# A change to a kernel

A Trainium2 kernel in raw Bass. Each change is traced through the code before it is run; then its result is given, and at the end why.

## The inputs

From the reference program:

~~~python
D_MODEL = 1024
BATCH = 1
SEQ = 1024
DEPTH = 1
DEC_BATCH = 8
DEC_SEQ = 4
PAST_LEN = 8192
PAGE_SIZE = 128
MIX_WIDTH = (3 * D_MODEL) // 2
GROUP_WIDTH = MIX_WIDTH // 3
RET_HEADS = 4
RET_DK = GROUP_WIDTH // RET_HEADS
RET_DV = GROUP_WIDTH // RET_HEADS
RET_CHUNK = 128
LRU_WIDTH = GROUP_WIDTH
LRU_BLOCKS = 8
LRU_BLOCK_W = LRU_WIDTH // LRU_BLOCKS
LRU_C = 8.0
CONV_W = 4
SWA_HEADS = 4
SWA_KV_HEADS = 2
SWA_GROUP = SWA_HEADS // SWA_KV_HEADS
SWA_HEAD_DIM = GROUP_WIDTH // SWA_HEADS
WINDOW = 128
NORM_EPS = 1e-6
NEG_INF = -1e30
SPLIT_SIZES = (RET_HEADS * RET_DK, RET_HEADS * RET_DK, RET_HEADS * RET_DV, RET_HEADS * RET_DV,
               LRU_WIDTH, LRU_WIDTH,
               SWA_HEADS * SWA_HEAD_DIM, SWA_KV_HEADS * SWA_HEAD_DIM, SWA_KV_HEADS * SWA_HEAD_DIM,
               SWA_HEADS * SWA_HEAD_DIM)
IN_WIDTH = sum(SPLIT_SIZES)
SPLIT_IDX = tuple(sum(SPLIT_SIZES[:i + 1]) for i in range(len(SPLIT_SIZES) - 1))
_drawn_inputs = setup_inputs
def setup_inputs(seed: int = 0) -> dict:
    key = jax.random.key(seed)
    ks = jax.random.split(key, 24)
    f32 = jnp.float32
    nrm = lambda k, shape: jax.random.normal(k, shape, dtype=f32)
    u = jax.random.uniform(ks[19], (DEPTH, LRU_WIDTH), dtype=f32, minval=0.9, maxval=0.999)
    p = jnp.power(u, 1.0 / LRU_C)
    lru_lambda = jnp.log(p) - jnp.log1p(-p)
    return {
        'x_prompt': nrm(ks[0], (BATCH, SEQ, D_MODEL)),
        'x_sample': nrm(ks[1], (DEC_BATCH, DEC_SEQ, D_MODEL)),
        'state_ret': 0.5 * nrm(ks[2], (DEPTH, DEC_BATCH, RET_HEADS, RET_DK, RET_DV)),
        'state_lru': 0.5 * nrm(ks[3], (DEPTH, DEC_BATCH, LRU_WIDTH)),
        'state_conv': nrm(ks[4], (DEPTH, DEC_BATCH, CONV_W - 1, LRU_WIDTH)),
        'cache_swa_k': nrm(ks[5], (DEPTH, DEC_BATCH, WINDOW, SWA_KV_HEADS, SWA_HEAD_DIM)),
        'cache_swa_v': nrm(ks[6], (DEPTH, DEC_BATCH, WINDOW, SWA_KV_HEADS, SWA_HEAD_DIM)),
        'norm_g': 1.0 + 0.02 * nrm(ks[7], (DEPTH, D_MODEL)),
        'w_in': nrm(ks[8], (DEPTH, D_MODEL, IN_WIDTH)) * D_MODEL ** -0.5,
        'w_out': nrm(ks[9], (DEPTH, MIX_WIDTH, D_MODEL)) * MIX_WIDTH ** -0.5,
        'ret_norm_g': 1.0 + 0.02 * nrm(ks[10], (DEPTH, RET_HEADS * RET_DV)),
        'conv_w': nrm(ks[11], (DEPTH, CONV_W, LRU_WIDTH)) * CONV_W ** -0.5,
        'conv_b': 0.02 * nrm(ks[12], (DEPTH, LRU_WIDTH)),
        'w_rgate': nrm(ks[13], (DEPTH, LRU_BLOCKS, LRU_BLOCK_W, LRU_BLOCK_W)) * LRU_BLOCK_W ** -0.5,
        'b_rgate': 0.02 * nrm(ks[14], (DEPTH, LRU_WIDTH)),
        'w_igate': nrm(ks[15], (DEPTH, LRU_BLOCKS, LRU_BLOCK_W, LRU_BLOCK_W)) * LRU_BLOCK_W ** -0.5,
        'b_igate': 0.02 * nrm(ks[16], (DEPTH, LRU_WIDTH)),
        'lru_lambda': lru_lambda,
        'q_norm_g': 1.0 + 0.02 * nrm(ks[17], (DEPTH, SWA_HEAD_DIM)),
        'k_norm_g': 1.0 + 0.02 * nrm(ks[18], (DEPTH, SWA_HEAD_DIM)),
        'attn_sinks': nrm(ks[20], (DEPTH, SWA_HEADS)),
    }
def setup_inputs(seed=0):
    import zlib
    import numpy as np
    out = dict(_drawn_inputs(seed))
    spreads = {}
    factors = {'ret_norm_g': 23.288,
     'b_rgate': 8.0,
     'b_igate': 7.087,
     'q_norm_g': 49.637,
     'k_norm_g': 9.03,
     'attn_sinks': 64.0}
    for name, (base, spread) in spreads.items():
        noise = np.random.default_rng([zlib.crc32(name.encode()), seed]).standard_normal(out[name].shape)
        drawn = base * np.exp(spread * noise) if base else spread * noise
        out[name] = __import__('jax').numpy.asarray(drawn.astype(out[name].dtype))
    for name, factor in factors.items():
        out[name] = (out[name] * factor).astype(out[name].dtype)
    return out
~~~

## The kernel

This version passes the check below. Parts that the changes do not touch are left out, as marked.

~~~python
from contextlib import ExitStack
import numpy as np
import concourse.bass as bass
from concourse import mybir
F32 = mybir.dt.float32
F32R = mybir.dt.float32r
ALU = mybir.AluOpType
ACT = mybir.ActivationFunctionType
AX = mybir.AxisListType
P = 128
D = 1024
SEQ = 1024
DB, DS = 8, 4
NS = DB * DS
TOK = SEQ + NS
NT = SEQ // P
KD = D // P
GW = 512
H = 4
DH = GW // H
KM = 3 * GW // P
W_IN = 9 * GW
PIECES = 4
UNIT = 256
NU = W_IN // UNIT
CH = TOK // 3
# ... lines 27 to 32 left out
XS = 4
AKEYS = WINDOW + NS
UNITS = [("v", 0), ("qk", 0), ("v", 1), ("qk", 1), ("qk", 2), ("qk", 3), ("gB", 0), ("gB", 1),
         ("xb", 0), ("xb", 1), ("gC", 0), ("gC", 1), ("kvC", 0), ("qC", 0), ("kvC", 1), ("qC", 1),
         ("gA", 0), ("gA", 1)]
# ... lines 38 to 43 stand in the diff
    kind, i = UNITS[u]
# ... lines 45 to 50 stand in the diff
N_CR = 1316
C_BIAS, C_BIASS = 0, 1024
N_CC = C_BIASS + 2 * AKEYS
def layer(nc, io):
    gammas = [float(1.0 - 2.0 ** (-5.0 - h)) for h in range(H)]
    with ExitStack() as ctx:
        def sb(name, shape, dt=F32, scope=ctx):
            return scope.enter_context(nc.sbuf_tensor(name, shape, dt))
        def sem(name):
            return ctx.enter_context(nc.semaphore(name))
        big = sb("big", [P, 25088], F32R)
        h_hi = big[:, 0:KD * TOK].rearrange("p (k n) -> p k n", k=KD)
        h_lo = big[:, KD * TOK:2 * KD * TOK].rearrange("p (k n) -> p k n", k=KD)
        w_base = 2 * KD * TOK
        wsz = KD * UNIT
# ... lines 66 to 75 stand in the diff
        ones = sb("ones", [P, P])
        par = sb("par", [P, N_PAR])
# ... lines 78 to 84 stand in the diff
        sp_t = sb("sp_t", [P, 8, H])
        flat = mixed[:, 0:2 * H, :].rearrange("p a n -> p (a n)")
        x_in = [flat[:, i * D:(i + 1) * D] for i in range(XS)]
        g_row = flat[:, XS * D:(XS + 1) * D]
        x_sq = flat[:, (XS + 1) * D:(XS + 2) * D]
        qk = [mixed[:, 2 * H + 2 * (h % 2):2 * H + 2 * (h % 2) + 2, :] for h in range(H)]
        with ExitStack() as r:
# ... lines 92 to 99 left out
            S = sb("S", [P, 2, P], scope=r)
# ... lines 101 to 112 left out
        with ExitStack() as r:
            kT = sb("kT", [P, 2, TOK], scope=r)
            v_c = sb("v_c", [P, 2, NT + 1, DH], scope=r)
            cc = sb("cc", [P, N_CC], scope=r)
            qn = sb("qn", [P, 2, 2 * DH], scope=r)
            kn = sb("kn", [P, 2, DH], scope=r)
            qT = sb("qT", [P, 2, 2 * P], scope=r)
            pr = sb("pr", [P, 2, 2, 2 * P], scope=r)
# ... lines 121 to 139 stand in the diff
            lru_set xb_set tails_turned tails_copied
            k_ss k_pow kn_set kT_done kT_set q_ss q_pow qn_half qn_set qT_done qT_set
# ... lines 142 to 148 stand in the diff
            return stat[:, i:i + n]
        block = ctx.enter_context(nc.Block())
        def tile_rows(t):
            return P if t < NT else NS
        def chunk_cols(c):
            return slice(c * P, c * P + tile_rows(c))
        n_stores = {}
        @block.sync
        def _(sp):
            def store(dst, src, name):
                sp.dma_start(dst, src).then_inc(S_[name], 16)
                n_stores[name] = n_stores.get(name, 0) + 16
            def load_w(u):
                if u > 0:
                    sp.wait_ge(S_["w_hi_set"], PIECES * u)
                    sp.wait_ge(S_["w_lo_set"], PIECES * u)
                sp.dma_start(raw[:], io["w_units"][u]).then_inc(S_["raw_in"], 16)
# ... lines 166 to 217 left out
            for half in range(2):
                if half:
                    sp.wait_ge(S_["sav_done"], 1)
                    sp.dma_start(cache[:], io["cache_k"][:, :, 1].rearrange("b w d -> w b d")).then_inc(
                        S_["kcache_in"], 16)
                for t in (NT - 1, NT):
                    n9 = 9 * half + t
                    sp.wait_ge(S_["kn_set"], n9 + 1)
# ... lines 226 to 229 left out
                    for b in range(DB):
                        rows = slice(b * DS, (b + 1) * DS)
                        store(io["s_k"][b, WINDOW - DS:WINDOW, half], kn[rows, n9 % 2, :], "stored_kv")
                        store(io["s_v"][b, WINDOW - DS:WINDOW, half], v_c[rows, half, t, :], "stored_kv")
                load_w(15 + 2 * half)
                sp.wait_ge(S_["kc_turned"], 2 * half + 2)
                sp.dma_start(cache[:], io["cache_v"][:, :, half].rearrange("b w d -> w b d")).then_inc(
                    S_["vcache_in"], 16)
                if half == 0:
# ... lines 239 to 252 stand in the diff
                sp.wait_ge(S_["y_set"], 2 * t + 2)
                if t < NT:
                    store(io["y_prompt"][t * P:(t + 1) * P, :], y_out[:, t % 2, :], f"stored_y{t % 2}")
                else:
                    store(io["y_sample"], y_out[0:NS, t % 2, :], f"stored_y{t % 2}")
                if t + 2 <= NT:
                    sp.dma_start(x_res[0:tile_rows(t + 2), t % 2, :], x_rows(t + 2)).then_inc(
                        S_[f"x_again{t % 2}"], 16)
            for name, n in n_stores.items():
                sp.wait_ge(S_[name], n)
# ... lines 263 to 283 left out
        def _(pe):
            def three_pass(out, a_hi, a_lo, b_hi, b_lo, first, last):
# ... lines 286 to 291 stand in the diff
                if half == 0:
                    if j == 0:
                        pe.wait_ge(S_["w_lo_set"], PIECES * (u + 1))
                        pe.wait_ge(S_["w_hi_set"], PIECES * (u + 1))
                    if g >= 3:
                        name, n = freed(*GROUPS[g - 3])
                        pe.wait_ge(S_[name], n)
                for k in range(4 * half, 4 * half + 4):
                    if UNITS[u][0] in TOKEN_MAJOR:
# ... lines 301 to 306 stand in the diff
                        mt, c = j // 3, j % 3
                        cols = slice(c * CH, (c + 1) * CH)
                        w = [w_part(u % 2, i)[:, k * UNIT + mt * P:k * UNIT + (mt + 1) * P] for i in range(2)]
                        mm = three_pass(bank[:, 0:CH], w[0], w[1], h_hi[:, k, cols], h_lo[:, k, cols],
                                        k == 0, k == KD - 1)
                if half == 1:
                    mm.then_inc(S_["proj_done"], 1)
            def turn_x(t):
                n = tile_rows(t)
                pe.wait_ge(S_["x_scaled"], t + 1)
                for q in range(2):
                    bank = bb[2 * (t % 2) + q]
                    if t >= 2:
                        pe.wait_ge(S_["h_lo_set"], 2 * (t - 2) + q + 1)
                    for i in range(4):
                        k = 4 * q + i
                        mm = pe.transpose(bank[:, i * P:i * P + n], x_in[t % XS][0:n, k * P:(k + 1) * P],
                                          ident[0:n, 0:n])
                    mm.then_inc(S_["x_turned_b" if q else "x_turned_a"], 1)
            def ret_one(m):
                hd, c = divmod(m, 9)
                n, cols = tile_rows(c), chunk_cols(c)
# ... lines 329 to 339 left out
            def ret_two(m):
# ... lines 341 to 350 left out
                if c < NT:
                    mm = pe.matmul(o[:, 0:DH], sT[:, m % 2, :], v, start=True, stop=(c == 0))
                    if c > 0:
                        pe.wait_ge(S_["s_set"], m)
                        mm = pe.matmul(o[:, 0:DH], q_dec[:, m % 2, :], S[:, hd % 2, :], start=False, stop=True)
                else:
                    pe.wait_ge(S_["s0_in"], 16 * (hd + 1))
                    mm = pe.matmul(o[:, 0:NS], v, sT[0:n, m % 2, 0:n], start=True, stop=False,
                                   skip_group_check=True)
                    for b in range(DB):
                        cols = slice(b * DS, (b + 1) * DS)
                        mm = pe.matmul(o[:, cols], s0[:, b, :], q_dec[:, m % 2, cols], start=False,
# ... lines 363 to 369 left out
                if c < NT:
                    mm = pe.matmul(bb[3][:, 0:DH], k_dec[:, m % 2, :], v, start=True, stop=True)
                else:
                    pe.wait_ge(S_["vsel_set"], DB * (hd + 1))
                    mm = pe.matmul(bb[3][:, :], k_dec[0:n, m % 2, :],
# ... lines 375 to 441 left out
            def att_scores(half, t):
                n8 = 8 * half + t
                pe.wait_ge(S_["qT_set"], 9 * half + t + 1)
                if n8 > 0:
                    pe.wait_ge(S_["biased"], n8)
                for g in range(2):
                    lo = P if t == 0 else 0
                    mm = pe.matmul(bb[1][:, g * 2 * P + lo:(g + 1) * 2 * P],
                                   qT[:, (9 * half + t) % 2, g * P:(g + 1) * P],
                                   kT[:, half, (t - 1) * P + lo:(t + 1) * P], start=(g == 0), stop=True,
                                   skip_group_check=True)
                mm.then_inc(S_["sc_done"], 1)
            def att_turn(half, t):
                n8 = 8 * half + t
                pe.wait_ge(S_["pr_set"], n8 + 1)
                if n8 > 0:
                    pe.wait_ge(S_["pT_set"], n8)
                for kt in range(1 if t == 0 else 0, 2):
                    for g in range(2):
                        mm = pe.transpose(bb[2][:, (kt * 2 + g) * P:(kt * 2 + g + 1) * P],
                                          pr[:, n8 % 2, g, kt * P:(kt + 1) * P], ident[:])
                mm.then_inc(S_["pT_done"], 1)
            def att_values(half, t):
                n8 = 8 * half + t
                pe.wait_ge(S_["pT_set"], n8 + 1)
                if n8 > 0:
                    pe.wait_ge(S_["mix_c"], n8)
                for kt in range(1 if t == 0 else 0, 2):
                    mm = pe.matmul(bb[3][:, 0:2 * P], v_c[:, half, t - 1 + kt, :],
                                   pT[:, n8 % 2, kt * 2 * P:(kt + 1) * 2 * P], start=(kt == 0 or t == 0),
                                   stop=(kt == 1))
                mm.then_inc(S_["av_done"], 1)
            def cache_turn(half, q):
# ... lines 475 to 481 left out
                for i in range(4):
                    mm = pe.transpose(bb[4][:, i * P:(i + 1) * P], cache[:, 4 * q + i, :], ident[:])
# ... lines 484 to 486 left out
            def samp_scores(half):
# ... lines 488 to 493 left out
                mm = pe.matmul(bb[4][0:NS, 2 * NS:4 * NS], kT[:, half, SEQ:TOK], q, start=False, stop=True,
                               skip_group_check=True)
                mm.then_inc(S_["ssT_done"], 1)
            def samp_turn(half):
                pe.wait_ge(S_["ssT_set"], half + 1)
                pe.transpose(bb[4][0:64, 0:P], kcT[:, 0, 0:64], ident[:])
                pe.transpose(bb[4][0:64, P:P + NS], kcT[0:NS, 0, 64:128], ident[0:NS, 0:NS]).then_inc(
                    S_["ss_done"], 1)
            def samp_pturn(half):
# ... lines 503 to 506 left out
                pe.transpose(bb[4][0:NS, 64:128], pn, ident[0:64, 0:64]).then_inc(S_["spT_done"], 1)
            def samp_values(half):
                pe.wait_ge(S_["spT_set"], half + 1)
                pe.wait_ge(S_["vcache_in"], 16 * (half + 1))
                pe.matmul(bb[4][:, 0:64], v_c[0:NS, half, NT, :], kcT[0:NS, 4, 64:128], start=True, stop=False,
                          skip_group_check=True)
                for b in range(DB):
                    mm = pe.matmul(bb[4][:, 8 * b:8 * b + 8], cache[:, b, :], kcT[:, 4, 8 * b:8 * b + 8],
                                   start=False, stop=(b == DB - 1), skip_group_check=True)
                mm.then_inc(S_["sav_done"], 1)
# ... lines 517 to 528 stand in the diff
                    samp_scores(half)
                if s == 24:
# ... lines 531 to 535 left out
            def side(u, s):
# ... lines 537 to 554 left out
                if UNITS[u][0] == "qC" and s == 1:
                    turn_k(9 * UNITS[u][1] + NT)
# ... lines 557 to 559 left out
            for u in range(NU):
                for j in range(n_groups(u)):
# ... lines 562 to 593 stand in the diff
                act.wait_ge(S_["raw_in"], 16 * (u + 1))
                if u >= 2:
                    act.wait_ge(S_["proj_done"], FIRST_GROUP[u - 1])
                cols = slice(piece * wsz // PIECES, (piece + 1) * wsz // PIECES)
                act.activation(w_part(u % 2, 0)[:, cols], raw[:, cols], ACT.Copy).then_inc(S_["w_hi_set"], 1)
            def x_stat(t):
                n = tile_rows(t)
                act.wait_ge(S_[f"x_tile{t % XS}"], 16 * (t // XS + 1))
                if t > 0:
                    act.wait_ge(S_["x_ss"], t)
                act.activation(x_sq[0:n, :], x_in[t % XS][0:n, :], ACT.Square,
                               accum_out=stat[0:n, t % XS:t % XS + 1]).then_inc(S_["x_ss"], 1)
            def x_hi(t):
                n = tile_rows(t)
                for q in range(2):
                    act.wait_ge(S_["x_turned_b" if q else "x_turned_a"], t + 1)
# ... lines 610 to 615 stand in the diff
                act.wait_ge(S_["proj_done"], g + 1)
                bank = pb[g % 3]
                mt, c = j // 3, j % 3
                cols = slice(c * CH, (c + 1) * CH)
# ... lines 620 to 690 left out
            def k_stat(u, j):
# ... lines 692 to 701 left out
                bank = pb[g % 3]
# ... lines 703 to 732 left out
            def att_exp(half, t):
                n8 = 8 * half + t
                act.wait_ge(S_["mx_set"], n8 + 1)
                lo = P if t == 0 else 0
                c = 32 + 8 * (n8 % 2)
                for g in range(2):
                    act.activation(pr[:, n8 % 2, g, lo:], pr[:, n8 % 2, g, lo:], ACT.Exp,
                                   bias=stat[:, c + g:c + g + 1],
                                   accum_out=stat[:, c + 4 + g:c + 5 + g]).then_inc(S_["ex_set"], 1)
                act.activation(stat[:, c + 2:c + 4], stat[:, c + 2:c + 4], ACT.Exp).then_inc(S_["ex_set"], 1)
            def att_pcopy(half, t):
                n8 = 8 * half + t
                act.wait_ge(S_["pT_done"], n8 + 1)
                if n8 >= 2:
                    act.wait_ge(S_["av_done"], n8 - 1)
                lo = 2 * P if t == 0 else 0
                act.activation(pT[:, n8 % 2, lo:], bb[2][:, lo:], ACT.Copy).then_inc(S_["pT_set"], 1)
            def cache_copy(half, q):
                act.wait_ge(S_["kc_turned"], 2 * half + q + 1)
                act.activation(kcT[:, 4 * q:4 * q + 4, :], bb[4][:, :].rearrange("p (b n) -> p b n", b=4),
                               ACT.Copy).then_inc(S_["kc_copied"], 1)
            def samp_copy(half):
                act.wait_ge(S_["ssT_done"], half + 1)
                act.activation(kcT[:, 0, 0:64], bb[4][:, 0:64], ACT.Copy).then_inc(S_["ssT_part"], 1)
                act.activation(kcT[0:NS, 0, 64:128], bb[4][0:NS, 64:128], ACT.Copy).then_inc(S_["ssT_set"], 1)
# ... lines 758 to 763 left out
            def samp_pcopy(half):
                act.wait_ge(S_["spT_done"], half + 1)
# ... lines 766 to 777 stand in the diff
                    samp_copy(half)
                if s == 26:
# ... lines 780 to 782 left out
            def side(u, s):
                if s in W_AT and u + 1 < NU:
                    w_hi(u + 1, W_AT.index(s))
                if (u, s) == (1, 4):
# ... lines 787 to 794 stand in the diff
                    act.wait_ge(S_["o_ms"], RET_UNIT[u] + 1)
                    act.activation(o_rs[:, 1, :], o_rs[:, 0, :], ACT.Sqrt).then_inc(S_["o_root"], 1)
# ... lines 797 to 800 left out
                if UNITS[u][0] == "kvC" and s % 2 == 1 and s >= 3:
                    k_copy(9 * UNITS[u][1] + (s - 3) // 2)
                if UNITS[u][0] == "qC" and s == 1:
                    k_copy(9 * UNITS[u][1] + NT)
                if att_slot(u, s):
                    att_side(*att_slot(u, s))
# ... lines 807 to 828 stand in the diff
                act.activation(sp_t[:, 0, :], par[:, PAR["lam"]:PAR["lam"] + H], ACT.Abs).then_inc(
# ... lines 830 to 839 left out
            for u in range(NU):
                for j in range(n_groups(u)):
                    if u == 0:
                        if j + 3 <= NT:
                            x_stat(j + 3)
# ... lines 845 to 850 stand in the diff
                        q_stat(u, j)
# ... lines 852 to 861 stand in the diff
            def link(ins):
                count[0] += 1
                ins.then_inc(S_["chain_v"], 1)
                dve.wait_ge(S_["chain_v"], count[0])
            def w_low(u, piece):
                dve.wait_ge(S_["w_hi_set"], PIECES * u + piece + 1)
                cols = slice(piece * wsz // PIECES, (piece + 1) * wsz // PIECES)
                dve.tensor_tensor(w_part(u % 2, 1)[:, cols], raw[:, cols], w_part(u % 2, 0)[:, cols].bitcast(F32),
                                  ALU.subtract).then_inc(S_["w_lo_set"], 1)
            def x_scale(t):
                n = tile_rows(t)
                dve.wait_ge(S_["x_pow"], t + 1)
                if t == 0:
                    dve.wait_ge(S_["norm_in"], 32)
                dve.scalar_tensor_tensor(out=x_in[t % XS][0:n, :], in0=x_in[t % XS][0:n, :],
                                         scalar=stat[0:n, 52 + t % XS:53 + t % XS], in1=g_row[0:n, :],
                                         op0=ALU.mult, op1=ALU.mult).then_inc(S_["x_scaled"], 1)
            def x_lo(t):
# ... lines 880 to 889 stand in the diff
                dve.wait_ge(S_["scores_done"], m + 1)
# ... lines 891 to 906 left out
            def ret_state(m):
# ... lines 908 to 914 left out
                elif c < NT:
                    ins = dve.scalar_tensor_tensor(out=S[:, hd % 2, :], in0=S[:, hd % 2, :],
# ... lines 917 to 921 left out
            def samp_state(hd, q):
                part = s0[:, 4 * q:4 * q + 4, :].rearrange("p b e -> p (b e)")
# ... lines 924 to 959 left out
            def conv(f):
# ... lines 961 to 975 left out
                for j in range(1, CONV):
                    dve.scalar_tensor_tensor(out=out_p, in0=xb[:, i, j:j + SEQ], scalar=w[j], in1=out_p,
                                             op0=ALU.mult, op1=ALU.add)
                    last = dve.scalar_tensor_tensor(out=out_s, in0=samp[:, :, j:j + DS], scalar=w[j], in1=out_s,
# ... lines 980 to 1010 left out
            def k_norm(u, j):
# ... lines 1012 to 1015 left out
                dve.wait_ge(S_["k_ss"], 2 * n9 + 2)
# ... lines 1017 to 1023 left out
            def q_norm(u, j):
# ... lines 1025 to 1030 left out
                for i in range(2):
                    c = 24 + 2 * (n9 % 2) + i
                    ins = dve.scalar_tensor_tensor(out=qn[0:n, n9 % 2, i * DH:(i + 1) * DH],
                                                   in0=pb[g % 3][0:n, i * DH:(i + 1) * DH],
# ... lines 1035 to 1049 stand in the diff
                c = 32 + 8 * (n8 % 2)
                dve.wait_ge(S_["sc_done"], n8 + 1)
                if n8 == 0:
                    dve.wait_ge(S_["cc_in"], 16)
                if n8 >= 2:
                    dve.wait_ge(S_["pT_done"], n8 - 1)
                bias = cc[:, C_BIAS + half * 512:C_BIAS + (half + 1) * 512].rearrange("p (g n) -> p g n", g=2)
                ins = dve.scalar_tensor_tensor(out=pr[:, n8 % 2, :, lo:],
                                               in0=bb[1][:, :].rearrange("p (g n) -> p g n", g=2)[:, :, lo:],
                                               scalar=SCALE, in1=bias[:, :, lo:], op0=ALU.mult, op1=ALU.add)
                ins.then_inc(S_["biased"], 1)
                dve.wait_ge(S_["biased"], n8 + 1)
                sink = par[:, PAR["sink"] + 2 * half:PAR["sink"] + 2 * half + 2]
                link(dve.tensor_reduce(stat[:, c:c + 2], pr[:, n8 % 2, :, lo:], AX.X, ALU.max))
                link(dve.tensor_tensor(stat[:, c:c + 2], stat[:, c:c + 2], sink, ALU.max))
                link(dve.tensor_scalar(stat[:, c:c + 2], stat[:, c:c + 2], -1.0, None, ALU.mult))
                dve.tensor_tensor(stat[:, c + 2:c + 4], stat[:, c:c + 2], sink, ALU.add).then_inc(
                    S_["mx_set"], 1)
            def att_probs(half, t):
                n8 = 8 * half + t
                lo = P if t == 0 else 0
                c = 32 + 8 * (n8 % 2)
                dve.wait_ge(S_["ex_set"], 3 * n8 + 3)
                link(dve.tensor_tensor(stat[:, c + 4:c + 6], stat[:, c + 4:c + 6], stat[:, c + 2:c + 4], ALU.add))
                link(dve.reciprocal(stat[:, c + 4:c + 6], stat[:, c + 4:c + 6]))
                for g in range(2):
                    ins = dve.tensor_scalar(pr[:, n8 % 2, g, lo:], pr[:, n8 % 2, g, lo:],
                                            stat[:, c + 4 + g:c + 5 + g], None, ALU.mult)
                ins.then_inc(S_["pr_set"], 1)
# ... lines 1079 to 1084 left out
            def samp_max(half):
# ... lines 1086 to 1094 left out
                dve.tensor_tensor(stat[0:64, 49:50], stat[0:64, 48:49], sink, ALU.add).then_inc(S_["smx_set"], 1)
# ... lines 1096 to 1101 left out
            def samp_mix(half):
                dve.wait_ge(S_["sav_done"], half + 1)
                for g in range(2):
                    m = mixed[:, 2 * H + 2 * half + g, SEQ:TOK].rearrange("p (b i) -> p b i", b=DB)
                    o = bb[4][:, 0:64].rearrange("p (b g i) -> p b g i", b=DB, g=2)[:, :, g, :]
# ... lines 1107 to 1116 stand in the diff
                    samp_max(half)
# ... lines 1118 to 1121 left out
            def side(u, s):
# ... lines 1123 to 1132 left out
                if u == 1 and s == 3:
                    dve.wait_ge(S_["st_turned"], 1)
                    dve.tensor_copy(st_T[:].rearrange("p f n -> p (f n)"), bb[4][:, 0:H * NS]).then_inc(
                        S_["st_copied"], 1)
                if (u, s) == (1, 6):
# ... lines 1138 to 1145 stand in the diff
                    lru_m2(LRU_AT["m2"][u, s])
                if (u, s) in LRU_AT["scan"]:
# ... lines 1148 to 1150 left out
            for u in range(NU):
# ... lines 1152 to 1159 left out
                for j in range(n_groups(u)):
                    if u == 0:
                        if j + 3 <= NT:
                            x_scale(j + 3)
# ... lines 1164 to 1169 stand in the diff
                        q_norm(u, j)
                    if UNITS[u][0] == "gA":
                        e = 6 * UNITS[u][1] + j
                        dve.wait_ge(S_["act_freed"], freed(u, j)[1])
                        row, cols = e // 3, slice((e % 3) * CH, (e % 3 + 1) * CH)
# ... lines 1175 to 1193 stand in the diff
            count = [0]
            def link(ins):
                count[0] += 1
                ins.then_inc(S_["chain_p"], 1)
                pool.wait_ge(S_["chain_p"], count[0])
# ... lines 1199 to 1202 left out
            def ret_qdec(m):
# ... lines 1204 to 1207 left out
                if c == 0:
                    pool.wait_ge(S_["act_freed"], freed(UNITS.index(("qk", hd)), 5)[1])
# ... lines 1210 to 1213 left out
                pool.tensor_tensor(q_dec[:, m % 2, 0:n], qk[hd][:, 0, chunk_cols(c)], dec, ALU.mult).then_inc(
# ... lines 1215 to 1273 left out
    rows = [(b, g, s) for b in range(DB) for g in range(2) for s in range(DS)]
    for half in range(2):
# ... lines 1276 to 1307 left out
    for half in range(2):
# ... lines 1309 to 1335 left out
    io = {k: nc.dram_tensor(k, v.shape, F32, kind="ExternalInput").ap() for k, v in arrays.items()}
    for name, shape in OUTS.items():
        io[name] = nc.dram_tensor(f"out_{name}", shape, F32, kind="ExternalOutput").ap()
# ... lines 1339 to 1341 left out
~~~

## The check

Each version is built for the chip and then run in the instruction-level simulator with its race detector on. The run must end, and the outputs must be finite and agree with the reference within bounds. A version can fail by a data race, a semaphore race, a deadlock, NaN or inf, wrong values, a read of memory that it has not written, or a refusal by the build. The simulator fills memory that was never written with NaN and refuses most reads of bytes that still belong to an earlier tile. The race detector takes semaphore waits and drains, with what follows from them, as order. Queue order serves between TensorE's matmuls and transposes, except in the row-tile case below; on another engine it does not order a compute instruction's write after an earlier compute instruction's read, whatever the distance. It also counts as data races, when nothing orders them, two engines on one PSUM bank and 32-partition quadrant, reads included; two matmuls from different row tiles of one tiling mode into one bank and quadrant; and two Pool instructions in which different Q7 cores both read or both write the same 16 partitions, the cores being counted from each operand's start partition. A wait on an engine's compute instruction covers its earlier compute instructions. Most reads of SBUF or PSUM bytes last written under another tensor's name are refused, padding included.

## Change 1, to the kernel above

~~~diff
--- before.py
+++ after.py
@@ -38,6 +38,7 @@
 TOKEN_MAJOR = ("v", "kvC", "qC")
 def n_groups(u):
     return NT + 1 if UNITS[u][0] in TOKEN_MAJOR else 6
+FOLDS = [u for u in range(NU) if UNITS[u][0] in TOKEN_MAJOR]
 FIRST_GROUP = [sum(n_groups(v) for v in range(u)) for u in range(NU + 1)]
 GROUPS = [(u, j) for u in range(NU) for j in range(n_groups(u))]
 def freed(u, j):
@@ -45,6 +46,8 @@
     if kind in ("kvC", "qC"):
         return "kn_set" if kind == "kvC" else "qn_set", 9 * i + j + 1
     return "act_freed", sum(UNITS[v][0] not in ("kvC", "qC") for v, _ in GROUPS[:FIRST_GROUP[u] + j + 1])
+K_ORDER = [*range(H, KM), *range(H)]
+M_ROWS = (slice(H, KM), slice(0, H))
 PAR = {"ret_g": 0, "conv_w": 4, "conv_b": 20, "b_r": 24, "b_i": 28, "lam": 32, "sink": 36, "sink_s": 40}
 N_PAR = 42
 C_MASK, C_QDEC, C_KDEC, C_MASKS, C_QDECS, C_VSEL = 0, 512, 1024, 1028, 1156, 1284
@@ -66,10 +69,11 @@
         def w_part(slot, part):
             a = w_base + (2 * slot + part) * wsz
             return big[:, a:a + wsz]
-        def wo_part(k, part):
-            a = w_base + 2 * D * k if k < 2 else (k - 2) * 2 * D if k < KM - 2 else \
-                w_base + 2 * wsz + (k - KM + 2) * 2 * D
+        def wo_part(i, part):
+            a = w_base + 2 * D * i if i < 2 else (i - 2) * 2 * D if i < KM - 2 else \
+                w_base + 2 * wsz + (i - KM + 2) * 2 * D
             return big[:, a + part * D:a + (part + 1) * D]
+        h_samp = sb("h_samp", [P, KD, 2 * NS], F32R)
         mixed = sb("mixed", [P, 3 * H, TOK])
         raw = sb("raw", [P, wsz])
         ident = sb("ident", [P, P])
@@ -78,7 +82,6 @@
         gain = sb("gain", [P, 2, DH])
         st_T = sb("st_T", [P, H, NS])
         tails = sb("tails", [P, H, 36])
-        tail_rows = sb("tail_rows", [36, GW])
         stat = sb("stat", [P, 64])
         neghalf = sb("neghalf", [P, NS])
         junk = sb("junk", [P, UNIT])
@@ -121,19 +124,25 @@
             pT = sb("pT", [P, 2, 4 * P], scope=r)
             cache = sb("cache", [P, DB, DH], scope=r)
             kcT = sb("kcT", [P, DB, P], scope=r)
+            tail_rows = sb("tail_rows", [36, GW], scope=r)
         with ExitStack() as r:
             gate_tmp = sb("gate_tmp", [P, 2, CH], scope=r)
-            m_hi = sb("m_hi", [P, 2, KM, P], F32R, scope=r)
-            m_lo = sb("m_lo", [P, 2, KM, P], F32R, scope=r)
+            m_parts = sb("m_parts", [P, 2, 2 * KM * P], F32R, scope=r)
+            m_hi = m_parts[:, :, 0:KM * P].rearrange("p s (k n) -> p s k n", k=KM)
+            m_lo = m_parts[:, :, KM * P:].rearrange("p s (k n) -> p s k n", k=KM)
+            m_samp = m_parts[:, NT % 2, 0:KM * 2 * NS].rearrange("p (k n) -> p k n", k=KM)
             x_res = sb("x_res", [P, 2, D], scope=r)
             y_out = sb("y_out", [P, 2, D], scope=r)
         pb = [ctx.enter_context(nc.psum_tensor(f"proj{i}", [P, 512], F32)) for i in range(3)]
         bb = [ctx.enter_context(nc.psum_tensor(f"branch{i}", [P, 512], F32)) for i in range(5)]
+        y_banks = [(bb[0], bb[1]), (bb[2], bb[3]), (pb[0], pb[1])]
+        ys_banks = (bb[4], pb[2])
+        wo_raw = [raw[:, 0:D], raw[:, D:2 * D], y_out[:, 0, :], y_out[:, 1, :]]
         names = """norm_in const_in cr_in wg_in cc_in x_tile0 x_tile1 x_tile2 x_tile3 raw_in s0_in kcache_in vcache_in
-            x_again0 x_again1 wo_in0 wo_in1
+            x_again0 x_again1 wo_in0 wo_in1 wo_in2 wo_in3
             stored_cache stored_ret stored_tails stored_kv stored_y0 stored_y1
-            ones_set x_ss x_pow x_scaled x_turned_a x_turned_b h_hi_set h_lo_set
-            w_hi_set w_lo_set proj_done act_freed
+            ones_set x_ss x_pow x_scaled x_turned_a x_turned_b h_hi_set h_lo_set hs_hi_set hs_lo_set
+            w_hi_set w_lo_set proj_done act_freed fold_set folded
             scores_done kturn_done masked kdec_set qdec_set vsel_set o_done kv_done kv2_done s_set s2_set
             o_ss o_pow o_ms o_root o_set oT_done mix_a
             st_turned st_copied lam_exp decay_set conv_set gates_done gates_read exp_set m2_set m_set
@@ -142,7 +151,7 @@
             sc_done biased mx_set ex_set pr_set pT_done pT_set av_done mix_c
             kc_turned kc_copied ssT_done ssT_part ssT_set ss_done smx_set sex_set spr_set spT_done
             spT_part spT_set sav_done smix_half smix_c
-            mix_g m_hi_set m_lo_set y_done y_set
+            mix_g m_hi_set m_lo_set y_done y_set ys_done ys_part ys_copied
             chain_v chain_a chain_p""".split()
         S_ = {n: sem(n) for n in names}
         def stat_col(i, n=1):
@@ -239,14 +248,14 @@
                     load_w(16)
             sp.wait_ge(S_["w_hi_set"], PIECES * NU)
             sp.wait_ge(S_["w_lo_set"], PIECES * NU)
-            for k in range(KM):
-                if k >= 2:
-                    sp.wait_ge(S_["w_hi_set"], PIECES * NU + k - 1)
-                    sp.wait_ge(S_["w_lo_set"], PIECES * NU + k - 1)
-                sp.dma_start(raw[:, (k % 2) * D:(k % 2 + 1) * D], io["w_out"][k * P:(k + 1) * P, :]).then_inc(
-                    S_[f"wo_in{k % 2}"], 16)
-                if k == 1:
+            for i, k in enumerate(K_ORDER):
+                if i >= 4:
+                    sp.wait_ge(S_["w_hi_set"], PIECES * NU + i - 3)
+                    sp.wait_ge(S_["w_lo_set"], PIECES * NU + i - 3)
+                if i == 2:
                     sp.wait_ge(S_["m_hi_set"], 1)
+                sp.dma_start(wo_raw[i % 4], io["w_out"][k * P:(k + 1) * P, :]).then_inc(S_[f"wo_in{i % 4}"], 16)
+                if i == 3:
                     for t in range(2):
                         sp.dma_start(x_res[:, t, :], x_rows(t)).then_inc(S_[f"x_again{t}"], 16)
             for t in range(NT + 1):
@@ -286,6 +295,13 @@
                 pe.matmul(out, a_lo, b_hi, start=first, stop=False)
                 pe.matmul(out, a_hi, b_lo, start=False, stop=False)
                 return pe.matmul(out, a_hi, b_hi, start=False, stop=last)
+            def sample_pass(out, a, b_hi, b_lo, first, last):
+                if first:
+                    pe.matmul(out[0:2 * NS, :], a, b_hi, start=True, stop=False)
+                mm = pe.matmul(out[0:NS, :], a[:, 0:NS], b_lo, start=False, stop=False)
+                if not first:
+                    mm = pe.matmul(out[0:2 * NS, :], a, b_hi, start=False, stop=last)
+                return mm
             def group_half(u, j, half):
                 g = FIRST_GROUP[u] + j
                 bank = pb[g % 3]
@@ -301,6 +317,9 @@
                         n = tile_rows(j)
                         cols = chunk_cols(j)
                         w = [w_part(u % 2, i)[:, k * UNIT:(k + 1) * UNIT] for i in range(2)]
+                        if j == NT:
+                            mm = sample_pass(bank[:, 0:UNIT], h_samp[:, k, :], w[0], w[1], k == 0, k == KD - 1)
+                            continue
                         mm = three_pass(bank[0:n, 0:UNIT], h_hi[:, k, cols], h_lo[:, k, cols], w[0], w[1],
                                         k == 0, k == KD - 1)
                     else:
@@ -517,12 +536,12 @@
             def att_side(half, s):
                 if s % 2 == 1 and 0 <= (s - 3) // 2 <= NT and s >= 3:
                     att_q(9 * half + (s - 3) // 2)
-                if s % 2 == 0 and 0 <= (s - 4) // 2 < NT:
-                    att_scores(half, (s - 4) // 2)
-                if s % 2 == 0 and 0 <= (s - 8) // 2 < NT:
-                    att_turn(half, (s - 8) // 2)
-                if s % 2 == 1 and 0 <= (s - 11) // 2 < NT:
-                    att_values(half, (s - 11) // 2)
+                if s % 2 == 1 and 0 <= (s - 5) // 2 < NT:
+                    att_scores(half, (s - 5) // 2)
+                if s % 2 == 0 and 0 <= (s - 10) // 2 < NT:
+                    att_turn(half, (s - 10) // 2)
+                if s % 2 == 0 and 0 <= (s - 12) // 2 < NT:
+                    att_values(half, (s - 12) // 2)
                 if s in (18, 19):
                     cache_turn(half, s - 18)
                 if s == 22:
@@ -562,32 +581,53 @@
                     if u == 0:
                         pe.wait_ge(S_["h_hi_set"], 2 * j + 2)
                         pe.wait_ge(S_["h_lo_set"], 2 * j + 2)
+                        if j == NT:
+                            pe.wait_ge(S_["hs_hi_set"], 2)
+                            pe.wait_ge(S_["hs_lo_set"], 2)
                     for half in range(2):
                         group_half(u, j, half)
                         if u == 0 and half == 0 and j + 2 <= NT:
                             turn_x(j + 2)
                         side(u, 2 * j + half)
-            def out_tile(t, k):
-                n = tile_rows(t)
-                if k == 0:
-                    pe.wait_ge(S_["m_lo_set"], t + 1)
-                    pe.wait_ge(S_["m_hi_set"], t + 1)
-                    if t >= 2:
-                        pe.wait_ge(S_["y_set"], 2 * t - 2)
+            def out_tile(t, i):
+                k = K_ORDER[i]
+                if i == 0 or k == 0:
+                    pe.wait_ge(S_["m_lo_set"], 2 * t + (1 if i == 0 else 2))
+                    pe.wait_ge(S_["m_hi_set"], 2 * t + (1 if i == 0 else 2))
+                if i == 0 and t == 2:
+                    name, c = freed(NU - 1, 5)
+                    pe.wait_ge(S_[name], c)
+                if i == 0 and t >= 3:
+                    pe.wait_ge(S_["y_set"], 2 * t - 4)
                 for q in range(2):
                     cols = slice(q * 512, (q + 1) * 512)
-                    mm = three_pass(bb[2 * (t % 2) + q][0:n, :], m_hi[:, t % 2, k, 0:n], m_lo[:, t % 2, k, 0:n],
-                                    wo_part(k, 0)[:, cols], wo_part(k, 1)[:, cols], k == 0, k == KM - 1)
-                    if k == KM - 1:
+                    out = y_banks[t % 3][q][:, :]
+                    if t == NT:
+                        mm = pe.matmul(out[0:2 * NS, :], m_samp[:, k, :], wo_part(i, 0)[:, cols],
+                                       start=(i == 0), stop=(i == KM - 1))
+                    else:
+                        mm = three_pass(out, m_hi[:, t % 2, k, :], m_lo[:, t % 2, k, :],
+                                        wo_part(i, 0)[:, cols], wo_part(i, 1)[:, cols], i == 0, i == KM - 1)
+                    if i == KM - 1:
+                        mm.then_inc(S_["ys_done" if t == NT else "y_done"], 1)
+            LEAD = KM - 3
+            for i in range(KM):
+                pe.wait_ge(S_["w_hi_set"], PIECES * NU + i + 1)
+                pe.wait_ge(S_["w_lo_set"], PIECES * NU + i + 1)
+                out_tile(0, i)
+                if i < LEAD:
+                    out_tile(1, i)
+            for i in range(LEAD, KM):
+                out_tile(1, i)
+            for t in range(2, NT + 1):
+                for i in range(KM):
+                    out_tile(t, i)
+            for i in range(KM):
+                for q in range(2):
+                    mm = pe.matmul(ys_banks[q][0:NS, :], m_samp[:, K_ORDER[i], 0:NS],
+                                   wo_part(i, 1)[:, q * 512:(q + 1) * 512], start=(i == 0), stop=(i == KM - 1))
+                    if i == KM - 1:
                         mm.then_inc(S_["y_done"], 1)
-            for k in range(KM):
-                pe.wait_ge(S_["w_hi_set"], PIECES * NU + k + 1)
-                pe.wait_ge(S_["w_lo_set"], PIECES * NU + k + 1)
-                out_tile(0, k)
-                out_tile(1, k)
-            for t in range(2, NT + 1):
-                for k in range(KM):
-                    out_tile(t, k)
         @block.scalar
         def _(act):
             def w_hi(u, piece):
@@ -610,6 +650,19 @@
                     act.activation(h_hi[:, 4 * q:4 * q + 4, chunk_cols(t)],
                                    bb[2 * (t % 2) + q][:, :].rearrange("p (k n) -> p k n", k=4)[:, :, 0:n],
                                    ACT.Copy).then_inc(S_["h_hi_set"], 1)
+                    if t == NT:
+                        act.activation(h_samp[:, 4 * q:4 * q + 4, 0:NS],
+                                       bb[2 * (t % 2) + q][:, :].rearrange("p (k n) -> p k n", k=4)[:, :, 0:n],
+                                       ACT.Copy).then_inc(S_["hs_hi_set"], 1)
+            def fold_copy(u):
+                g, f = FIRST_GROUP[u] + NT, FOLDS.index(u)
+                act.wait_ge(S_["proj_done"], g + 1)
+                if UNITS[u][0] == "kvC":
+                    act.wait_ge(S_["k_ss"], 2 * (9 * UNITS[u][1] + NT))
+                if UNITS[u][0] == "qC":
+                    act.wait_ge(S_["q_ss"], 2 * (9 * UNITS[u][1] + NT))
+                act.activation(junk[0:NS, :], pb[g % 3][NS:2 * NS, 0:UNIT], ACT.Copy).then_inc(S_["fold_set"], 1)
+                act.wait_ge(S_["folded"], f + 1)
             def evacuate(u, j):
                 kind, i = UNITS[u]
                 g = FIRST_GROUP[u] + j
@@ -766,12 +819,12 @@
                 act.activation(kcT[:, 4, 0:64], bb[4][:, 0:64], ACT.Copy).then_inc(S_["spT_part"], 1)
                 act.activation(kcT[0:NS, 4, 64:128], bb[4][0:NS, 64:128], ACT.Copy).then_inc(S_["spT_set"], 1)
             def att_side(half, s):
-                if s % 2 == 1 and 0 <= (s - 9) // 2 < NT:
-                    att_pcopy(half, (s - 9) // 2)
+                if s % 2 == 0 and 0 <= (s - 10) // 2 < NT:
+                    att_pcopy(half, (s - 10) // 2)
                 if s % 2 == 1 and s >= 3 and (s - 3) // 2 <= NT:
                     q_copy(9 * half + (s - 3) // 2)
-                if s % 2 == 1 and 0 <= (s - 5) // 2 < NT:
-                    att_exp(half, (s - 5) // 2)
+                if s % 2 == 0 and 0 <= (s - 6) // 2 < NT:
+                    att_exp(half, (s - 6) // 2)
                 if s in (18, 19):
                     cache_copy(half, s - 18)
                 if s == 23:
@@ -787,8 +840,11 @@
                     lam_exp()
                 if (u, s) in ((17, 6), (17, 8)):
                     wo_high((s - 6) // 2)
-                if (u, s) in ((17, 9), (17, 11)):
-                    m_high((s - 9) // 2)
+                if (u, s) in ((17, 3), (17, 4)):
+                    m_high(s - 3, 0)
+                if (u, s) == (17, 10):
+                    m_high(0, 1)
+                    m_high(1, 1)
                 if u in RET_UNIT and 1 <= s < 10:
                     ret_norm(9 * RET_UNIT[u] + s - 1)
                 if u in RET_UNIT and s == 11:
@@ -807,22 +863,24 @@
                 if (u, s) == (TAILS_AT[0], TAILS_AT[1] + 1):
                     act.wait_ge(S_["tails_turned"], 1)
                     act.activation(tail_rows[:], bb[4][0:36, :], ACT.Copy).then_inc(S_["tails_copied"], 1)
-            def wo_high(k):
-                act.wait_ge(S_[f"wo_in{k % 2}"], 16 * (k // 2 + 1))
-                act.wait_ge(S_["proj_done"], FIRST_GROUP[NU - 1 if k < 2 else NU])
-                act.activation(wo_part(k, 0), raw[:, (k % 2) * D:(k % 2 + 1) * D], ACT.Copy).then_inc(
-                    S_["w_hi_set"], 1)
-            def m_high(t):
+            def wo_high(i):
+                act.wait_ge(S_[f"wo_in{i % 4}"], 16 * (i // 4 + 1))
+                act.wait_ge(S_["proj_done"], FIRST_GROUP[NU - 1 if i < 2 else NU])
+                act.activation(wo_part(i, 0), wo_raw[i % 4], ACT.Copy).then_inc(S_["w_hi_set"], 1)
+            def m_high(t, piece):
                 n = tile_rows(t)
-                if t == 0:
+                if t == 0 and piece == 0:
                     act.wait_ge(S_["smix_c"], 2)
                     act.wait_ge(S_["mix_c"], 16)
                     act.wait_ge(S_["stored_kv"], n_stores["stored_kv"])
                 last = min(SEQ if t < NT else TOK, (t + 1) * P)
-                act.wait_ge(S_["mix_g"], 9 + -(-last // CH))
+                if piece == 1:
+                    act.wait_ge(S_["mix_g"], 9 + -(-last // CH))
                 if t >= 2:
                     act.wait_ge(S_["y_done"], 2 * (t - 1))
-                act.activation(m_hi[:, t % 2, :, 0:n], mixed[:, :, chunk_cols(t)], ACT.Copy).then_inc(
+                rows = M_ROWS[piece]
+                hi = m_hi[:, t % 2, rows, :] if t < NT else m_samp[:, rows, 0:NS]
+                act.activation(hi, mixed[:, rows, chunk_cols(t)], ACT.Copy).then_inc(
                     S_["m_hi_set"], 1)
             def lam_exp():
                 act.wait_ge(S_["const_in"], 64)
@@ -845,6 +903,8 @@
                         if j + 2 <= NT:
                             x_hi(j + 2)
                     side(u, 2 * j)
+                    if j == NT:
+                        fold_copy(u)
                     if UNITS[u][0] == "kvC":
                         k_stat(u, j)
                     elif UNITS[u][0] == "qC":
@@ -852,10 +912,16 @@
                     else:
                         evacuate(u, j)
                     side(u, 2 * j + 1)
-            for k in range(2, KM):
-                wo_high(k)
+            for i in range(2, KM):
+                wo_high(i)
             for t in range(2, NT + 1):
-                m_high(t)
+                for piece in range(2):
+                    m_high(t, piece)
+            act.wait_ge(S_["stored_y1"], 16 * (NT // 2))
+            act.wait_ge(S_["ys_done"], 2)
+            for q in range(2):
+                act.activation(y_out[0:NS, 1, q * 512:(q + 1) * 512], y_banks[NT % 3][q][NS:2 * NS, :],
+                               ACT.Copy).then_inc(S_["ys_copied"], 1)
         @block.vector
         def _(dve):
             count = [0]
@@ -880,10 +946,17 @@
                 n = tile_rows(t)
                 for q in range(2):
                     dve.wait_ge(S_["h_hi_set"], 2 * t + q + 1)
+                    if t == NT:
+                        dve.wait_ge(S_["hs_hi_set"], q + 1)
                     dve.tensor_tensor(h_lo[:, 4 * q:4 * q + 4, chunk_cols(t)],
                                       bb[2 * (t % 2) + q][:, :].rearrange("p (k n) -> p k n", k=4)[:, :, 0:n],
                                       h_hi[:, 4 * q:4 * q + 4, chunk_cols(t)].bitcast(F32),
                                       ALU.subtract).then_inc(S_["h_lo_set"], 1)
+                    if t == NT:
+                        dve.tensor_tensor(h_samp[:, 4 * q:4 * q + 4, NS:],
+                                          bb[2 * (t % 2) + q][:, :].rearrange("p (k n) -> p k n", k=4)[:, :, 0:n],
+                                          h_samp[:, 4 * q:4 * q + 4, 0:NS].bitcast(F32),
+                                          ALU.subtract).then_inc(S_["hs_lo_set"], 1)
             def ret_mask(m):
                 hd, c = divmod(m, 9)
                 n = tile_rows(c)
@@ -1035,15 +1108,17 @@
                                                    scalar=stat[0:n, c:c + 1], in1=gain[0:n, 0, :],
                                                    op0=ALU.mult, op1=ALU.mult)
                     ins.then_inc(S_["qn_set" if i else "qn_half"], 1)
-            def wo_low(k):
-                dve.wait_ge(S_["w_hi_set"], PIECES * NU + k + 1)
-                dve.tensor_tensor(wo_part(k, 1), raw[:, (k % 2) * D:(k % 2 + 1) * D],
-                                  wo_part(k, 0).bitcast(F32), ALU.subtract).then_inc(S_["w_lo_set"], 1)
-            def m_low(t):
-                n = tile_rows(t)
-                dve.wait_ge(S_["m_hi_set"], t + 1)
-                dve.tensor_tensor(m_lo[:, t % 2, :, 0:n], mixed[:, :, chunk_cols(t)],
-                                  m_hi[:, t % 2, :, 0:n].bitcast(F32), ALU.subtract).then_inc(S_["m_lo_set"], 1)
+            def wo_low(i):
+                dve.wait_ge(S_["w_hi_set"], PIECES * NU + i + 1)
+                dve.tensor_tensor(wo_part(i, 1), wo_raw[i % 4], wo_part(i, 0).bitcast(F32),
+                                  ALU.subtract).then_inc(S_["w_lo_set"], 1)
+            def m_low(t, piece):
+                n, rows = tile_rows(t), M_ROWS[piece]
+                dve.wait_ge(S_["m_hi_set"], 2 * t + piece + 1)
+                hi = m_hi[:, t % 2, rows, :] if t < NT else m_samp[:, rows, 0:NS]
+                lo = m_lo[:, t % 2, rows, :] if t < NT else m_samp[:, rows, NS:]
+                dve.tensor_tensor(lo, mixed[:, rows, chunk_cols(t)], hi.bitcast(F32), ALU.subtract).then_inc(
+                                      S_["m_lo_set"], 1)
             def att_max(half, t):
                 n8 = 8 * half + t
                 lo = P if t == 0 else 0
@@ -1107,10 +1182,10 @@
                     ins = dve.tensor_tensor(m, o, m, ALU.mult)
                     ins.then_inc(S_["smix_c" if g else "smix_half"], 1)
             def att_side(half, s):
-                if s % 2 == 0 and 0 <= (s - 6) // 2 < NT:
-                    att_probs(half, (s - 6) // 2)
-                if s % 2 == 0 and 0 <= (s - 4) // 2 < NT:
-                    att_max(half, (s - 4) // 2)
+                if s % 2 == 1 and 0 <= (s - 7) // 2 < NT:
+                    att_probs(half, (s - 7) // 2)
+                if s % 2 == 1 and 0 <= (s - 5) // 2 < NT:
+                    att_max(half, (s - 5) // 2)
                 if s % 2 == 0 and 0 <= (s - 12) // 2 < NT:
                     att_mix(half, (s - 12) // 2)
                 if s == 25:
@@ -1138,8 +1213,11 @@
                     softplus()
                 if (u, s) in ((17, 7), (17, 9)):
                     wo_low((s - 7) // 2)
-                if (u, s) in ((17, 10), (17, 11)):
-                    m_low(s - 10)
+                if (u, s) in ((17, 4), (17, 5)):
+                    m_low(s - 4, 0)
+                if (u, s) == (17, 10):
+                    m_low(0, 1)
+                    m_low(1, 1)
                 if (u, s) in LRU_AT["conv"]:
                     conv(LRU_AT["conv"][u, s])
                 if (u, s) in LRU_AT["m2"]:
@@ -1164,6 +1242,11 @@
                         if j + 2 <= NT:
                             x_lo(j + 2)
                     side(u, 2 * j)
+                    if j == NT:
+                        bank = pb[(FIRST_GROUP[u] + j) % 3]
+                        dve.wait_ge(S_["fold_set"], FOLDS.index(u) + 1)
+                        dve.tensor_tensor(bank[0:NS, 0:UNIT], bank[0:NS, 0:UNIT], junk[0:NS, :],
+                                          ALU.add).then_inc(S_["folded"], 1)
                     if UNITS[u][0] == "kvC":
                         k_norm(u, j)
                     if UNITS[u][0] == "qC":
@@ -1175,19 +1258,30 @@
                         dve.tensor_tensor(mixed[:, row, cols], mixed[:, row, cols], gate_tmp[:, e % 2, :],
                                           ALU.mult).then_inc(S_["mix_g"], 1)
                     side(u, 2 * j + 1)
-            for k in range(2, KM):
-                wo_low(k)
+            for i in range(2, KM):
+                wo_low(i)
             for t in range(NT + 1):
                 n = tile_rows(t)
-                if 2 <= t + 1 <= NT:
-                    m_low(t + 1)
+                for piece in range(2):
+                    if t + 2 <= NT:
+                        m_low(t + 2, piece)
                 dve.wait_ge(S_[f"x_again{t % 2}"], 16 * (t // 2 + 1))
                 if t >= 2:
                     dve.wait_ge(S_[f"stored_y{t % 2}"], 16 * (t // 2))
+                if t == NT:
+                    dve.wait_ge(S_["ys_done"], 2)
+                    for q in range(2):
+                        cols = slice(q * 512, (q + 1) * 512)
+                        link(dve.tensor_tensor(x_res[0:n, t % 2, cols], y_banks[t % 3][q][0:n, :],
+                                               x_res[0:n, t % 2, cols], ALU.add))
+                        dve.wait_ge(S_["ys_copied"], q + 1)
+                        link(dve.tensor_tensor(x_res[0:n, t % 2, cols], y_out[0:n, 1, cols],
+                                               x_res[0:n, t % 2, cols], ALU.add))
+                banks = ys_banks if t == NT else y_banks[t % 3]
                 for q in range(2):
                     cols = slice(q * 512, (q + 1) * 512)
                     dve.wait_ge(S_["y_done"], 2 * t + q + 1)
-                    dve.tensor_tensor(y_out[0:n, t % 2, cols], bb[2 * (t % 2) + q][0:n, :],
+                    dve.tensor_tensor(y_out[0:n, t % 2, cols], banks[q][0:n, :],
                                       x_res[0:n, t % 2, cols], ALU.add).then_inc(S_["y_set"], 1)
         @block.gpsimd
         def _(pool):
~~~

### Trace

1. The hunks in order.
- Constants: `FOLDS`, `K_ORDER` = 4..11 then 0..3, `M_ROWS` = rows 4..11, then 0..3.
- `wo_part` is indexed by position. New `h_samp` [P,8,64] F32R. `tail_rows` moves into the attention scope.
- `m_hi`/`m_lo` become views of `m_parts`, with `m_samp` in slot 0. New bank pairs `y_banks`, `ys_banks`; four-deep `wo_raw` using `y_out`.
- Semaphores added: `wo_in2/3`, `hs_*`, `fold_set`, `folded`, `ys_*`.
- Sync: four-deep `w_out` loads.
- PE: `sample_pass`, shifted attention slots, `h_samp` waits, new output loop.
- ScalarE: `h_samp` copies, `fold_copy`, shifted slots, two-piece `m_high`, closing `ys_copied`.
- VectorE: `h_samp` low part, `wo_low` by position from `wo_raw`, two-piece `m_low` schedule, shifted slots, fold add, sample output adds.

2. Does the space still fit? Bytes per partition outside the scopes: big 100352, h_samp 2048, mixed 50688, raw 8192, ident 512, ones 512, par 168, gain 1024, st_T 512, tails 576, stat 256, neghalf 128, junk 1024, sp_t 128; total 166120. Attention scope: kT 8448, v_c 9216, cc 5376, qn 2048, kn 1024, qT 2048, pr, pT, cache and kcT 4096 each, tail_rows 2048; total 46592. The sum is 212712. The Trainium skill's SBUF page gives about 208 KiB usable, about 212,800, so only about 100 bytes remain. The retention scope faces an unchanged outer total. The fit is narrow but holds.

3. Can the last scope overwrite `tail_rows` before it is stored? It sits at scope bytes 44544..46592. The last scope ends at gate_tmp 2816 + m_parts 24576 + x_res 8192 + y_out 8192 = 43776. There is no overlap. The lines deciding what of the first scope shares those bytes are left out.

4. Is `sample_pass` arithmetic right? The stationary operand is 64 columns: 32 high, 32 low. Rows 0..31 get hi·b_hi plus hi·b_lo; rows 32..63 get lo·b_hi. For k=0 the 64-row matmul has `start=True` before the 32-row one; for k=7 the 64-row one comes last with `stop=True`. By the Trainium skill's PSUM page, a start clears the bank's `has_written` bits over the quadrants written, here 0 and 1, and later ones accumulate. The three products are all present after the fold.

5. Can the fold race or cycle? ScalarE waits `proj_done` g+1, copies rows 32..63 into junk, increments `fold_set`, then waits `folded` f+1. VectorE waits `fold_set`, adds into rows 0..31, increments `folded`. FOLDS is [0, 2, 12, 13, 14, 15], and both engines meet those units in that order. The bank's later reader on ScalarE stands after the `folded` wait; `k_norm` waits `k_ss` 2*n9+2, which follows it. PE reaches the second half of group 8 without needing VectorE's step 17. This closes.

6. Do the attention shifts form a cycle? For tile t: scores and max at step 2t+5, exp 2t+6, probs 2t+7, turn and pcopy 2t+10, values and mix 2t+12. One wait points forward: `att_max` at 2t+5 waits `pT_done` n8-1, so turn(t-2) at PE step 2t+6. That turn needs probs(t-2), VectorE step 2t+3, and pcopy(t-3), ScalarE step 2t+4, whose own needs lie earlier. The projection half before it waits on the group three back and, at a unit's first group, on that unit's weights, which VectorE finishes at step 10 of the unit before. For t=6 VectorE at 17 waits on PE at 18, the next unit's first step, for which bank g-3 has been freed. No printed cycle appears here.

7. Does the count of `m_hi_set` match the order of its increments? ScalarE: `if (u, s) in ((17, 3), (17, 4)): m_high(s - 3, 0)`, then at (17,10) `m_high(0, 1)` and `m_high(1, 1)`. Each call increments once:
- m_high(0,0): value 1, at (17,3)
- m_high(1,0): value 2, at (17,4)
- m_high(0,1): value 3, at (17,10)
- m_high(1,1): value 4, at (17,10)

VectorE waits by formula: `dve.wait_ge(S_["m_hi_set"], 2 * t + piece + 1)`. At (17,4), m_low(0,0) needs 1, which is met. At (17,5), m_low(1,0) needs 2*1+0+1 = 3, but ScalarE's second increment only brings 2. So VectorE at step 5 needs m_high(0,1) from ScalarE's step 10.

8. Can ScalarE deliver value 3 without VectorE moving? m_high(0,1) has piece 1: `act.wait_ge(S_["mix_g"], 9 + -(-last // CH))` with last = 128, CH = 1056/3 = 352, so it needs `mix_g` ≥ 10. `mix_g` comes only from VectorE's gA product, one per group. Unit 16 gives 6. In unit 17 VectorE runs side(17,2j), then the product for j, then side(17,2j+1). Step 5 is side 2·2+1, so products j = 0, 1, 2 have issued: `mix_g` = 9. The tenth, j = 3, stands after side(17,6), behind the blocked wait. Every printed increment of `m_hi_set` sits in `m_high` on ScalarE, whose queue holds m_high(0,1) next. VectorE waits for 3; ScalarE waits for `mix_g` 10; each needs the other. The cycle closes on every schedule.

9. Does the rest run earlier into a fault? The `m_high(0, 0)` waits on `smix_c` 2, `mix_c` 16 and `stored_kv` guard the overlay of kT, v_c, cc, qn, kn and qT. The `y_out` loads wait `m_hi_set` 1, which follows those, so cache, kcT and pT are finished with. In the late loop, t ≥ 2, ScalarE emits pieces in t-then-piece order, so 2t+piece+1 is right there; only tiles 0 and 1 are emitted in the other order. PE's waits on `m_hi_set` 2t+1 share the formula, but lie beyond the hang.

10. The forecast: the certain fault is the wait of m_low(1,0) for 3 at (17,5), against a count of 2 until VectorE itself passes step 6. The possible fault, `tail_rows` over unseen first-scope bytes, is unproven. The run is expected to stop in unit 17 with VectorE and ScalarE waiting on each other.

Verdict before the run: it deadlocks (chance of passing: 3 in 100).

### Result

The version deadlocked.

~~~text
DeadlockException: Deadlock detected!
simulate(): machine quiescent with 19 timeline(s) still parked — deadlock:
  core 0 I-218: parked on SemWait { wait: SyncWait { sync_type: semaphore, id: 136, ant_name: Some("w_lo_set"), wait_mode: sem_ge_imm, wait_value: Some(73), wait_reg: None }, receive_overhead_ns: 0 }
  core 0 I-4653: parked on SemWait { wait: SyncWait { sync_type: semaphore, id: 136, ant_name: Some("w_lo_set"), wait_mode: sem_ge_imm, wait_value: Some(73), wait_reg: None }, receive_overhead_ns: 12 }
  core 0 I-6511: parked on SemWait { wait: SyncWait { sync_type: semaphore, id: 208, ant_name: Some("mix_g"), wait_mode: sem_ge_imm, wait_value: Some(10), wait_reg: None }, receive_overhead_ns: 8 }
  core 0 I-7968: parked on SemWait { wait: SyncWait { sync_type: semaphore, id: 209, ant_name: Some("m_hi_set"), wait_mode: sem_ge_imm, wait_value: Some(3), wait_reg: None }, receive_overhead_ns: 7 }
[cut]
~~~

## Trying a fix

Steps 7 and 8 found this: VectorE's I-7968 waits for `m_hi_set` 3, ScalarE's I-6511 for `mix_g` 10, and the two PE-side `w_lo_set` 73 waits follow. Counts must match emission order for tiles 0 and 1, in `out_tile` too, where 2 does not cover tile 0's second piece.

~~~diff
--- before.py
+++ after.py
@@ -49,4 +49,6 @@
 K_ORDER = [*range(H, KM), *range(H)]
 M_ROWS = (slice(H, KM), slice(0, H))
+def m_count(t, piece):
+    return 2 * piece + t + 1 if t < 2 else 2 * t + piece + 1
 PAR = {"ret_g": 0, "conv_w": 4, "conv_b": 20, "b_r": 24, "b_i": 28, "lam": 32, "sink": 36, "sink_s": 40}
 N_PAR = 42
@@ -593,6 +595,6 @@
                 k = K_ORDER[i]
                 if i == 0 or k == 0:
-                    pe.wait_ge(S_["m_lo_set"], 2 * t + (1 if i == 0 else 2))
-                    pe.wait_ge(S_["m_hi_set"], 2 * t + (1 if i == 0 else 2))
+                    pe.wait_ge(S_["m_lo_set"], m_count(t, 0 if i == 0 else 1))
+                    pe.wait_ge(S_["m_hi_set"], m_count(t, 0 if i == 0 else 1))
                 if i == 0 and t == 2:
                     name, c = freed(NU - 1, 5)
@@ -1115,5 +1117,5 @@
             def m_low(t, piece):
                 n, rows = tile_rows(t), M_ROWS[piece]
-                dve.wait_ge(S_["m_hi_set"], 2 * t + piece + 1)
+                dve.wait_ge(S_["m_hi_set"], m_count(t, piece))
                 hi = m_hi[:, t % 2, rows, :] if t < NT else m_samp[:, rows, 0:NS]
                 lo = m_lo[:, t % 2, rows, :] if t < NT else m_samp[:, rows, NS:]
~~~

Tiles 0 and 1 now wait for 1, 2, 3, 4 in emission order, so VectorE passes (17, 5) on count 2 and reaches the tenth `mix_g`. PE waits for 3 before tile 0's rows 0..3. Later counts stay, and no space is added. The output phase has not yet run, and its bank, `m_samp` and `y_out` waits recount cleanly; the unseen scope sharing of `tail_rows` is the main remaining risk. Chance of passing: 83 in 100.

The patched version passed the check.

The pass confirms the renumbered waits; the patched version was not run on a chip. It cures the fault and gives up no overlap or part of the change. The `out_tile` hunk was not tested alone. "The two PE-side `w_lo_set` 73 waits" is false: `out_tile`'s loop waits for 73 once, at i = 0, and the other 73 is the sync queue's `PIECES * NU + i - 3` at i = 4. No further place to mend shows.

## Why change 1 failed

A wait for at least a count names a particular `m_high` call only if its number is that call's place in issue order. That rule is in the code: each call adds one, and `m_low` has to read what its own call wrote. Before the change each tile had one piece, issued in tile order, so `t + 1` was the right number.

A chip would hang as well; the Trainium skill's page on debugging hangs lists unsatisfiable semaphore waits as a cause (not run).

The trace in hindsight. The forecast before the run was right, by the real cause; steps 7 and 8 decide it and hold. The sums of step 2 (166120, 46592, 212712, about 100 to spare) recount the same.

Step 3 left `tail_rows` over unseen first-scope bytes open; the patched version keeps that placement and passed, which settles it for the checker. Step 7 tested only the first pieces, `m_low(0,0)` and `m_low(1,0)`; the formula was also too low for (0,1), 2 in place of 3. Step 6 rested partly on the left-out `att_slot`; the patched version keeps those shifted slots.

To carry over. When a producer's work is split into pieces or issued in a new order, list the increments in issue order and recompute every wait by hand, above all where the new order departs from the formula's, since a formula in tile-then-piece order can both over-wait and under-wait.
